# A change to a kernel

A Trainium2 kernel in raw Bass. Each change is traced through the code before it is run; then its result is given, and at the end why.

## The inputs

From the reference program:

~~~python
D_MODEL = 1024
BATCH = 1
SEQ = 512
DEPTH = 1
CHUNK = 64
MIX_WIDTH = D_MODEL
ATTN_WIDTH = MIX_WIDTH // 2
N_HEADS = 8
HEAD_DIM = ATTN_WIDTH // N_HEADS
POOL_WIDTH = MIX_WIDTH - ATTN_WIDTH
POOL_WINDOWS = (2, 4, 8, 16)
N_POOL_GROUPS = len(POOL_WINDOWS)
POOL_GROUP = POOL_WIDTH // N_POOL_GROUPS
IN_WIDTH = 3 * ATTN_WIDTH + N_HEADS + POOL_WIDTH
D_FF = -(-(8 * D_MODEL) // (3 * 256)) * 256
Q_BLOCK = 128
EPS = 1e-6
DEPTH_2 = 2
ROPE_THETA = 500000.0
NORM_EPS = 1e-6
N_MIXERS = 2
DA_HEADS = 8
DA_HEAD_DIM = D_MODEL // (2 * DA_HEADS)
DA_ROT = DA_HEAD_DIM // 4
MLA_HEADS = 16
MLA_Q_RANK = 384
MLA_KV_RANK = 256
MLA_NOPE = 64
MLA_ROPE = 32
MLA_V = 64
FFN_HIDDEN = 2816
CONV_WIDTH = 3
N_DA_LAYERS = (DEPTH_2 + N_MIXERS - 1) // N_MIXERS
N_MLA_LAYERS = DEPTH_2 // N_MIXERS
_drawn_inputs = setup_inputs
def setup_inputs(seed=0):
    out = dict(first_inputs(seed))
    for name, value in second_inputs(seed + 1).items():
        if name != "x":
            out[name + "_2"] = value
    return out
def setup_inputs(seed=0):
    import zlib
    import numpy as np
    out = dict(_drawn_inputs(seed))
    spreads = {}
    factors = {'attn_norm_g_2': 4.182,
     'ffn_norm_g_2': 6.633,
     'da_lam_q1_2': 8.0,
     'da_subln_g_2': 7.915,
     'mla_q_norm_g_2': 21.463,
     'mla_kv_norm_g_2': 23.728,
     'ffn_conv_b_2': 6.418,
     'final_norm_g_2': 32.286}
    for name, (base, spread) in spreads.items():
        noise = np.random.default_rng([zlib.crc32(name.encode()), seed]).standard_normal(out[name].shape)
        drawn = base * np.exp(spread * noise) if base else spread * noise
        out[name] = __import__('jax').numpy.asarray(drawn.astype(out[name].dtype))
    for name, factor in factors.items():
        out[name] = (out[name] * factor).astype(out[name].dtype)
    return out
~~~

## The kernel

This version passes the check below. Parts that the changes do not touch are left out, as marked.

~~~python
from contextlib import ExitStack
import concourse.bass as bass
from concourse import mybir
P = 128
S = 512
D = 1024
SLOT = 1024
FW = 528
EPS = 1e-6
PARTS = (range(0, 4), range(4, 8), range(8, 11))
BIG = float(2.0 ** 100)
F32 = mybir.dt.float32
# ... lines 13 to 16 left out
C_ID, C_MA, C_MC, C_ONE = 0, 128, 256, 384
# ... lines 18 to 23 left out
V_N1, V_N2, V_FG, V_AN, V_FN, V_PS, V_QN, V_KN, V_SL, V_CV = 0, 8, 16, 24, 40, 56, 60, 63, 65, 66
V_END = 66 + 352
LN_EXP = "natural_log_exp_and_others"
NT, NFS, NB, NRAW, NSP = 34, 9, 8, 2, 3
STN = 8
WAIT = "wait"
SIGNALS = {
# ... lines 31 to 37 stand in the diff
    "diag": {"dve": 1}, "over": {"pe": 1}, "over_copy": {"act": 1},
    "tok_qk": {"act": 1}, "tok_q": {"act": 1}, "tok_k": {"act": 1}, "tok_lat": {"act": 1}, "tok_f": {"act": 1},
    "rope": {"pool": 3}, "heads": {"pe": 1},
    "key_row": {"act": 1}, "score": {"pe": 1}, "max": {"dve": 1}, "exp": {"act": 1},
    "p_one": {"dve": 2}, "p_two": {"dve": 4}, "turn": {"pe": 1}, "value": {"pe": 1},
    "o_sq": {"act": 1}, "o_copy": {"act": 1}, "o_scale": {"dve": 1},
    "gate_in": {"dve": 2}, "gate_exp": {"act": 2}, "gate_log": {"dve": 1}, "gate_sum": {"pe": 1},
    "gate_base": {"dve": 1}, "gate_rows": {}, "gate_cq": {"act": 1},
    "scaled": {"dve": 1}, "silu": {"act": 1}, "tap2": {"act": 1}, "tap1": {"dve": 1}, "tap0": {"dve": 1},
    "prod": {"dve": 1}, "u_zero": {"pool": 1}, "window": {"pool": 1}, "ramp": {"pool": 1}, "less": {"dve": 1},
    "fg_cols": {"dve": 1}, "settle": {"dve": 1}, "lam_in": {"dve": 1}, "lam_exp": {"act": 1}, "lam": {"dve": 3},
# ... lines 49 to 53 left out
        self.kind = kind
# ... lines 55 to 57 left out
    done = turned = False
# ... lines 59 to 62 left out
        self.i, self.free, self.ready = i, [], []
class Ring:
    def __init__(self, n):
        self.fr = [Slot(i) for i in range(n)]
    def get(self):
        s = self.fr.pop(0)
        s.ready = []
        return s
    def put(self, s, *done):
        s.free = list(done)
        self.fr.append(s)
class Engine:
    def __init__(self, e):
        self.e, self.past = e, {}
    def wait_ge(self, sem, count):
        if self.past.get(id(sem), 0) < count:
            self.past[id(sem)] = count
            self.e.wait_ge(sem, count)
def counts(items):
    out = []
    for x in items:
        if isinstance(x, list):
            out += counts(x)
        elif x is not None:
            out.append(x)
    return out
LAG = {"pe": 100.0, "act": 40.0, "dve": 40.0, "pool": 120.0}
HIDDEN = {"pe": 0.0, "act": 85.0, "dve": 80.0, "pool": 0.0}
PATIENCE = {"pe": 100.0, "act": 60.0, "dve": 60.0, "pool": 0.0}
def width_of(ap):
    n = 1
    for x in ap.shape[1:]:
        n *= x
    return n
def takes(kind, eng, f):
    def mm(n):
        return max(110.0, n / 2.19)
    def act(n, cols=0):
        return 170.0 + 93.0 * cols + 0.83 * n
    def dve(n):
        return 150.0 + 1.04 * n
# ... lines 104 to 109 stand in the diff
            return 3 * mm(512)
        if kind == "score":
            return (3 if f["gate"] is None else 4) * mm((f["i"] + 1) * P) + 62
        if kind == "value":
            return 3 * sum(mm(n * P) for n in range(1, 5))
# ... lines 115 to 118 left out
        return {"gate_sum": 2500.0, "vec": 150.0}.get(kind, 440.0)
    if eng == "act":
        if kind in ("hi", "square"):
            return act(width_of(f["src"]), 0 if isinstance(f["scale"], float) else 1)
        if kind == "exp":
            return act(width_of(f["src"]), 1) + 290
        if kind == "tok_lat":
            return act(f["width"], 1)
        return {"whi": 1060.0, "tap2": 805.0, "silu": 625.0, "tok_qk": 890.0, "tok_q": 584.0, "tok_k": 482.0, "o_copy": 683.0,
                "key_row": 710.0, "root_exp": 450.0, "lat_sq": 660.0, "consts": 510.0, "vec": 220.0, "cvec": 470.0, "tok_f": 270.0,
                "gate_exp": 500.0, "lam_exp": 210.0}.get(kind, 600.0)
    if eng == "dve":
        if kind == "lo":
            n = width_of(f["src"])
            return dve(n) if f["scale"] is None else 1.45 * dve(n) if f["src"].shape[0] == P and n == S else 1.1 * dve(n)
        if kind == "max":
            return dve(width_of(f["src"]))
        if kind == "p_one":
            return 190.0 + 230 + 0.54 * width_of(f["p"])
        if kind == "p_two":
            return 420.0 + 440 + 1.55 * width_of(f["p1"])
        return {"wlo": 1273.0, "add": 682.0, "tap1": 743.0, "tap0": 743.0, "settle": 745.0, "diag": 880.0, "root_in": 165.0,
                "root_out": 760.0, "both_in": 370.0, "both_out": 370.0, "eighth": 170.0, "lam_in": 500.0, "lam": 500.0,
                "gate_in": 400.0, "gate_log": 190.0, "kv_mean": 170.0, "q_root": 170.0, "fg_cols": 160.0}.get(kind, 690.0)
    if kind == "rope":
        return 5000.0 if width_of(f["v1"]) == 256 else 2100.0
    return {"acc": 1595.0, "window": 1250.0, "kpe_copy": 1130.0, "k_zero": 520.0, "ramp": 220.0}.get(kind, 120.0)
def build(nc, a, out):
    with ExitStack() as ctx:
        def sb(name, shape, dt):
            return ctx.enter_context(nc.sbuf_tensor(name, shape, dt))
        def sem(name):
            return ctx.enter_context(nc.semaphore(name))
        XT = sb("XT", [P, 8, S], F32)
        RAW = sb("RAW", [P, NRAW, SLOT], F32)
        WH = sb("WH", [P, NSP, SLOT], F32R)
        WL = sb("WL", [P, NSP, SLOT], F32R)
        CN = sb("CN", [P, C_END], F32)
        RC = sb("RC", [P, 384], F32R)
        VEC = sb("VEC", [P, V_END], F32)
        TOK = sb("TOK", [P, 4, 672], F32)
        FS = sb("FS", [P, NFS, FW], F32)
        R = sb("R", [P, NT, S], F32R)
        KT = sb("KT", [P, 16, S], F32R)
        PT = sb("PT", [P, 2, 20 * P], F32R)
        SM = sb("SM", [P, 640], F32)
        BK = [ctx.enter_context(nc.psum_tensor(f"bk{i}", [P, S], F32)) for i in range(NB)]
        on = {f"{kind}_{eng}": sem(f"{kind}_{eng}") for kind, engs in SIGNALS.items() for eng in engs}
        s_raw = [sem(f"s_raw{i}") for i in range(NRAW)]
        s_x = [sem(f"s_x{i}") for i in range(4)]
        s_id, s_n1, s_cv, s_cn, s_st, s_tri, s_lm, s_c, s_fin = (sem(n) for n in (
            "s_id", "s_n1", "s_cv", "s_cn", "s_st", "s_tri", "s_lm", "s_c", "s_fin"))
        s_out = [sem(f"s_out{i}") for i in range(8)]
        IDN, ONES = CN[:, C_ID:C_ID + P], CN[:, C_ONE:C_ONE + P]
        IDR, MASK_C, MASK_H = RC[:, 0:P], RC[:, P:2 * P], RC[:, 2 * P:3 * P]
        def col(c):
            return VEC[:, c:c + 1]
        steps, made, newest = [], {}, {}
# ... lines 177 to 184 left out
        strands, ready_at, free_at = [], {}, dict.fromkeys(LAG, 0.0)
# ... lines 186 to 204 left out
        def step(kind, **fields):
            return kind, fields
# ... lines 207 to 214 left out
        serial, hot = [0], []
        def spawn(gen, rank=1):
            serial[0] += 1
            strands.append(Strand(gen, (rank, serial[0])))
            return strands[-1]
# ... lines 220 to 248 left out
        tiles, fsl, banks = Ring(NT), Ring(NFS), Ring(NB)
        taken = {"gemm": 0, "one": 0}
        cap = {"gemm": NB, "one": 4, "kept": 0}
        def bank(use="one"):
            while not banks.fr or taken[use] >= cap[use]:
                yield None
            taken[use] += 1
            b = banks.get()
            b.use = use
            return b
        def put_bank(b, *done):
            taken[b.use] -= 1
            banks.put(b, *done)
# ... lines 262 to 271 left out
        def fill(pair, n=0):
            while len(tiles.fr) < 2 + n:
                yield None
            pair.h, pair.l = tiles.get(), tiles.get()
            return pair
        queue = []
        def ticket():
            t = Group()
            queue.append(t)
            return t
        def fill_by(t, pairs):
            while queue[0] is not t:
                yield None
            for p in pairs:
                yield from fill(p, cap["kept"])
            queue.pop(0)
        def drop(pair, *done):
            tiles.put(pair.h, *done)
            tiles.put(pair.l, *done)
        def halves(dst_h, dst_l, src, after, scale=None, free=()):
            hi = yield step("hi", dst=dst_h, src=src, scale=1.0 if scale is None else scale, after=counts([*after, *free]))
            lo = yield step("lo", dst=dst_l, src=src, high=dst_h, scale=scale, after=[hi.act])
            return lo.dve
        def split_pair(pair, src, after, scale=None, rows=slice(0, P)):
            h, l = pair.h, pair.l
            lo = yield from halves(R[rows, h.i, :], R[rows, l.i, :], src, after, scale, h.free + l.free)
            pair.ready = [lo]
            return lo
        chunks = []
        def chunk(nk, width, *pieces):
            chunks.append((nk, width, pieces))
        def wap(w, r0, nk, c0, cw):
            return w[r0:r0 + nk * P, c0:c0 + cw].rearrange("(t p) c -> p t c", p=P)
        w_in, w_out = a["w_in"][0], a["w_out"][0]
        w_gate, w_up, w_down = a["w_gate"][0], a["w_up"][0], a["w_down"][0]
# ... lines 307 to 315 stand in the diff
                    chunk(n, 264, (0, wap(w, k * P, n, vo + g * 256, 256)), (256, wap(w, k * P, n, extra, 8)))
            else:
                for k in (0, 4):
                    chunk(4, 256, (0, wap(w, k * P, 4, vo + g * 256, 256)))
        def plan_rows(w, r0, nk):
            for c in (0, 512):
                for k in range(0, nk, 2):
                    chunk(2, 512, (0, wap(w, r0 + k * P, 2, c, 512)))
        def plan_last_rows(w, r0):
            for k in (0, 1):
                chunk(1, 1024, (0, wap(w, r0 + k * P, 1, 0, 1024)))
        def plan_ffn(part, pieces, down):
            for fb in PARTS[part]:
                for k in range(0, 8, 2):
# ... lines 330 to 336 stand in the diff
        plan_rows(w_out, 0, 2)
        chunk(4, 128, (0, a["w_pool"][0].rearrange("g c d -> c g d")))
        plan_rows(w_out, 512, 4)
        plan_last_rows(w_out, 256)
        for part in range(len(PARTS)):
            plan_ffn(part, ((w_gate, 0), (w_up, 0)), w_down)
        for g in range(4):
            plan_qk(qkv, g, 0, 1024)
# ... lines 345 to 367 left out
        landed, lands, w_split, w_low, w_used = [], {}, {}, {}, {}
        raw_cnt = [0] * NRAW
        for n, (nk, width, pieces) in enumerate(chunks):
            raw_cnt[n % NRAW] += 16 * len(pieces)
            landed.append(raw_cnt[n % NRAW])
        at, wires = [0], [0.0]
        def coming(n, t):
            nk, width, _ = chunks[n]
            wires[0] = max(wires[0], t) + nk * width * P * 4 / 190.0
            ready_at[id(s_raw[n % NRAW]), landed[n]] = wires[0] + 2500.0
        def high_weights(which):
            for n in which:
                while n >= NSP and n - NSP not in w_used or n >= NRAW and n not in lands:
                    yield None
                free = [w_used[n - NSP]] if n >= NSP else []
                w_split[n] = yield step("whi", n=n, after=[(s_raw[n % NRAW], landed[n]), *free])
        def low_weights(which):
            for n in which:
                while n not in w_split:
                    yield None
                st = w_split[n]
                lo = w_low[n] = yield step("wlo", n=n, after=[st.act])
                if n + NRAW < len(chunks):
                    emit("load", n=n + NRAW, of=lo)
                    lands[n + NRAW] = True
                    coming(n + NRAW, at_time(lo.dve))
        def weights():
            n = at[0]
            at[0] += 1
            while n not in w_low:
                yield None
            return n, chunks[n][0], w_low[n].dve
        def newest_use():
            return w_used[at[0] - 1]
        def gemm_f(X, nk_total, nm, evict, m0=0):
            bk, k = [None] * nm, 0
            while k < nk_total:
                n, nk, split = yield from weights()
                xs = [X[k + j] for j in range(nk)]
                while any(x.ready is None for x in xs):
# ... lines 408 to 418 left out
        def gemm_t(X, nk_total, width, evict):
            bk, k = [None] * 4, 0
            while k < nk_total:
                n, nk, split = yield from weights()
# ... lines 423 to 425 left out
                for t in range(4):
# ... lines 427 to 432 left out
                    if k + nk == nk_total:
                        spawn(evict(t, bk[t], st.pe))
                k += nk
        def root(x, n, inv_d, after):
            v, l, y, c, o = (small(n) for _ in range(5))
            st = yield step("root_in", x=x, v=v, inv_d=inv_d, after=counts(after))
# ... lines 439 to 441 left out
        class Norm:
            rooted = spread = b = None
            shut, uses, squared = False, 0, None
            def __init__(self, g=0, split=True, cols=None, sq_cols=None, bc=True, inv_d=1.0 / D, scaled=False):
                self.inv_d, self.bcast, self.scaled = inv_d, bc, scaled
                self.cols, self.sq_cols, self.g, self.split = cols, sq_cols, g, split
                self.sums = [None, None]
# ... lines 449 to 456 stand in the diff
                    spawn(self.square(f, 1), 2)
            def make(self, f):
                yield from fill(self.X[f])
                sc = self.cols[:, f:f + 1] if self.cols is not None else col(self.g + f)
                yield from split_pair(self.X[f], XT[:, f, :], x_done[f], sc)
            def square(self, f, which):
                sc = 1.0 if which == 0 else self.sq_cols[:, f:f + 1]
                s = yield from fslot()
                sq = yield step("square", dst=FS[:, s.i, 0:S], src=XT[:, f, :], scale=sc, after=counts([x_done[f], s.free]))
                self.squared = sq.act
                if self.sums[which] is None:
                    self.sums[which] = (s, sq.act)
                else:
# ... lines 470 to 473 left out
                    st = yield step("acc", acc=FS[:, acc.i, 0:S], x=FS[:, s.i, 0:S], after=counts([before, sq.act]))
                    self.sums[which] = (acc, st.pool)
                    fsl.put(s, st.pool)
                self.whole[which] += 1
            def total(self):
                r = self
                n = 2 if r.sq_cols is not None else 1
# ... lines 481 to 528 left out
        x_done = [[] for _ in range(8)]
# ... lines 530 to 542 left out
        def last_residual(O, nxt):
            ws, add = [], add_x(nxt)
            for ms in (range(6), range(6, 8)):
                bk = {}
                for k in (0, 1):
                    if len(ws) == k:
                        ws.append((yield from weights()))
                    n, _, split = ws[k]
                    while O[k].ready is None:
                        yield None
                    for m in ms:
                        if k == 0:
                            bk[m] = yield from bank("gemm")
                        st = yield step("gemm_f", n=n, m=m, bank=bk[m].i, xs=[(O[k].h.i, O[k].l.i)], start=k == 0, stop=k == 1,
                                        after=counts([split, O[k].ready, *(bk[m].free if k == 0 else [])]))
                        if k == 1:
                            spawn(add(m, bk[m], st.pe))
                    if m == 7:
                        w_used[n] = st.pe
            for pair in O:
                drop(pair, newest_use())
        def landing(s, t):
            ready_at[id(s), 16] = t
            return (s, 16)
# ... lines 567 to 606 stand in the diff
            put_bank(b, st.act)
            flags.vec = True
        def constants():
            while any(x.ready is None for x in N.X):
                yield None
            yield from vectors(V_N2, 66)
            fsl.put(stg[0], newest["act"])
            yield step("consts", after=[(s_cn, 16)])
            flags.consts = True
            b = yield from bank()
            st = yield step("cvec", bank=b.i, src=FS[0:88, stg[1].i, 0:4 * P], after=counts(b.free))
# ... lines 618 to 630 stand in the diff
        def turn_heads(c0, width, n, after, ups, put):
            b = yield from bank()
            st = yield step("heads", bank=b.i, c0=c0 + n * width, width=width, after=counts([b.free, after]))
            ups.append(st.pe)
            done = yield from put(n, BK[b.i], st.pe)
            put_bank(b, *done)
        def q_tiles(rows, Q):
            def put(n, bank, done):
                lo = yield from split_pair(Q[n], bank[0:rows, :], [done], rows=slice(0, rows))
                return [lo]
            return put
        def k_tiles(base):
            def put(n, bank, done):
                parts, his = [(base + (2 * n + x) * 2, slice(64 * x, 64 * x + 64)) for x in (0, 1)], []
                for i, r in parts:
                    st = yield step("hi", dst=KT[r, i, :], src=bank[r, :], scale=1.0, after=counts([done, kfree[i], kfree[i + 1]]))
                    his.append(st.act)
                for (i, r), hi in zip(parts, his):
                    st = yield step("lo", dst=KT[r, i + 1, :], src=bank[r, :], high=KT[r, i, :], scale=None, after=[hi])
                    kready[i] = [st.dve]
                return [st.dve]
            return put
        def k_tiles64(base):
            def put(n, bank, done):
                i = base + 2 * n
                while i not in lat.k:
                    yield None
                lo = yield from halves(KT[0:64, i, :], KT[0:64, i + 1, :], bank[0:64, :], [done], None, kfree[i] + kfree[i + 1])
                kready[i] = [lo, lat.k[i]]
                return [lo]
            return put
        def attention(groups, kind, lag):
# ... lines 663 to 667 left out
            state.scored = state.turned = state.headed = 0
# ... lines 669 to 741 left out
            def values(n):
# ... lines 743 to 747 left out
                pair = G.O[h if kind == "da" else h // 2]
# ... lines 749 to 762 left out
                O = BK[b.i]
# ... lines 764 to 782 left out
                else:
                    rows = slice(64 * odd, 64 * odd + 64)
# ... lines 785 to 825 left out
        def qkv_group(G, g, N, kind, spent, prior=None, before=None, between=None):
# ... lines 827 to 889 left out
        def gates():
# ... lines 891 to 908 left out
            cut = yield from split_pair(c, BK[b.i][0:8, :], [st.pe], rows=slice(0, 8))
# ... lines 910 to 966 left out
        def mix():
            n, nk, split = yield from weights()
# ... lines 969 to 1040 left out
        def settle(N):
# ... lines 1042 to 1047 left out
        def lam_sums():
            s = yield from fslot()
            emit("lam_load", i=s.i, after=counts(s.free))
            ready_at[id(s_lm), 64] = free_at["dve"] + 4000.0
            ls, subg = small(4), small(1)
            st = yield step("lam_in", i=s.i, ls=ls, after=[(s_lm, 64)])
            fsl.put(s, st.dve)
            st = yield step("lam_exp", ls=ls, after=[st.dve])
            st = yield step("lam", ls=ls, subg=subg, after=[st.act])
            for G in Gs:
                G.nlam, G.subg = ls[:, 3:4], subg
# ... lines 1059 to 1119 left out
        def mla_group(G, g, prior, before):
# ... lines 1121 to 1165 left out
            for n in range(4):
                spawn(turn_k(n))
                spawn(turn_q(n))
# ... lines 1169 to 1173 left out
            if g == 3:
                for pair in CX:
                    drop(pair, newest_use())
        fgg = small(8)
        def products():
            cap["gemm"], cap["kept"] = 5, 3
            spawn(gates(), 0)
            yield from qkv_group(A0, 0, N, "fg", False)
            attention([A0, A1], "fg", 2)
            yield from qkv_group(A1, 1, N, "fg", False, A0)
# ... lines 1184 to 1189 stand in the diff
            yield from residual(MX, 4)
            N2 = Norm(g=V_N2)
            spawn(gates_over())
            cap["gemm"] = 6
            yield from last_residual(A1.O, N2)
            st = yield step("fg_cols", dst=fgg, after=[])
            cap["gemm"], cap["kept"] = NB, 0
            last = Group()
            def da_norm():
                last.n = Norm(cols=fgg, sq_cols=VEC[:, V_FG:V_FG + 8])
                return last.n
# ... lines 1201 to 1207 stand in the diff
                prior, before = (Gs[g - 1] if g else A1), (Gs[g - 2] if g > 1 else None)
                yield from qkv_group(Gs[g], g, ND, "da", g == 3, prior, before, first_part() if g == 2 else None)
            for g in (1, 2):
                yield from till(Gs[g])
                yield from residual(Gs[g].O, 2)
            N3 = Norm(g=V_FN)
            cap["gemm"] = 6
            yield from last_residual(Gs[3].O, N3)
            cap["gemm"] = NB
# ... lines 1217 to 1221 left out
            cap["gemm"] = 5
# ... lines 1223 to 1255 left out
        def one_out(NL, t, c, g):
# ... lines 1257 to 1261 left out
            put_bank(b, st.dve)
            emit("out_store", t=t, c=c, src=FS[:, o.i, 0:S], after=[st.dve])
            fsl.put(o, (s_out[2 * t + c], 16))
        spawn(products(), 3)
        run()
        assert at[0] == len(chunks)
        def sync_program(e):
            w = Engine(e)
            def load(n):
                nk, width, pieces = chunks[n]
                dst = RAW[:, n % NRAW, 0:nk * width].rearrange("p (t c) -> p t c", c=width)
                for o, src in pieces:
                    e.dma_start(dst[:, :, o:o + src.shape[2]], src).then_inc(s_raw[n % NRAW], 16)
            x = a["x"][0]
            xq = x.rearrange("(t p) c -> p t c", p=P)
# ... lines 1277 to 1284 stand in the diff
            for name in ("norm1_g", "norm2_g", "final_g", "attn_norm_g_2", "ffn_norm_g_2", "pool_scale", "mla_q_norm_g_2",
                         "mla_kv_norm_g_2", "da_subln_g_2"):
                v = a[name].rearrange("(t p) -> t p", p=P) if name == "final_g" else a[name].rearrange("l (t p) -> (l t) p", p=P)
                if r0:
                    e.dma_start(FS[r0:r0 + v.shape[0], stg[0].i, 0:P], v).then_inc(s_st, 16)
                r0 += v.shape[0]
# ... lines 1291 to 1297 left out
            for st in steps:
                if st.kind == "load":
# ... lines 1300 to 1307 left out
                elif st.kind == "gate_rows":
                    for done in st.after:
                        w.wait_ge(*done)
                    for r0, src, dst in st.rows:
                        e.dma_start(FS[r0:29 + r0:4, dst, 0:S], R[0:8, src, :].bitcast(F32)).then_inc(s_c, 16)
# ... lines 1313 to 1317 left out
                elif st.kind == "fin_load":
                    for done in st.after:
                        w.wait_ge(*done)
                    for c in (0, 1):
                        src = a["final_norm_g_2"][512 * c:512 * c + 512].partition_broadcast(P)
                        e.dma_start(FS[:, st.at[c], 0:S], src).then_inc(s_fin, 16)
# ... lines 1324 to 1330 left out
        def tensor_program(e):
# ... lines 1332 to 1339 left out
            for st in steps:
                k = st.kind
                if k == "gemm_f":
# ... lines 1343 to 1347 left out
                    for j, (xh, xl) in enumerate(st.xs):
                        mm = three(BK[st.bank][:, :], wh[:, j, m:m + P], wl[:, j, m:m + P], R[:, xh, :], R[:, xl, :],
                                   st.start and j == 0, st.stop and j == top)
                    mm.then_inc(on["gemm_f_pe"], 1)
                elif k == "gemm_t":
                    for done in st.after:
                        w.wait_ge(*done)
                    nk, width, _ = chunks[st.n]
                    t, top = slice(st.t * P, st.t * P + P), len(st.xs) - 1
                    wh, wl = (x[:, st.n % NSP, 0:nk * width].rearrange("p (t c) -> p t c", c=width) for x in (WH, WL))
                    dst = BK[st.bank][:, 0:st.width]
                    for j, (xh, xl) in enumerate(st.xs):
                        e.matmul(dst, R[:, xh, t], wh[:, j, :], start=st.start and j == 0, stop=False)
                        e.matmul(dst, R[:, xl, t], wh[:, j, :], start=False, stop=False)
                        mm = e.matmul(dst, R[:, xh, t], wl[:, j, :], start=False, stop=st.stop and j == top)
                    mm.then_inc(on["gemm_t_pe"], 1)
                elif k == "mix":
                    for done in st.after:
# ... lines 1366 to 1371 stand in the diff
                    for t in range(4):
                        mm = turn(BK[st.bank][:, t * P:t * P + P], st.src[t])
                    mm.then_inc(on["x_turn_pe"], 1)
                elif k == "vec":
                    for done in st.after:
                        w.wait_ge(*done)
                    turn(BK[st.bank][:, 0:st.hi], st.src, CN[0:st.hi, C_ID:C_ID + st.hi]).then_inc(on["vec_pe"], 1)
                elif k == "cvec":
# ... lines 1380 to 1382 left out
                    for n in range(4):
                        mm = turn(BK[st.bank][:, 88 * n:88 * n + 88], st.src[:, n * P:n * P + P], CN[0:88, C_ID:C_ID + 88])
                    mm.then_inc(on["cvec_pe"], 1)
# ... lines 1386 to 1388 left out
                elif k == "sums":
                    for done in st.after:
                        w.wait_ge(*done)
                    for n, x in enumerate(st.xs):
                        for t in range(4):
                            mm = e.matmul(BK[st.bank][:, 4 * n + t:4 * n + t + 1], x[:, t * P:t * P + P], ONES[:, 0:1],
                                          start=True, stop=True)
                    mm.then_inc(on["sums_pe"], 1)
                elif k == "over":
                    for done in st.after:
                        w.wait_ge(*done)
                    for t in range(4):
                        mm = e.matmul(BK[st.bank][:, t * P:t * P + P], ONES, st.src[:, t * P:t * P + P], start=True, stop=True)
                    mm.then_inc(on["over_pe"], 1)
                elif k == "heads":
                    for done in st.after:
                        w.wait_ge(*done)
                    for t in range(4):
                        mm = turn(BK[st.bank][0:st.width, t * P:t * P + P], TOK[:, t, st.c0:st.c0 + st.width])
                    mm.then_inc(on["heads_pe"], 1)
# ... lines 1409 to 1421 left out
                elif k == "turn":
                    for done in st.after:
                        w.wait_ge(*done)
                    for j in range(st.i + 1):
                        o = (st.i - j if st.odd else j) * P
                        mm = turn(BK[st.bank][:, o:o + P], st.src[:, j * P:j * P + P])
                    mm.then_inc(on["turn_pe"], 1)
                elif k == "value":
                    for done in st.after:
                        w.wait_ge(*done)
                    for j, (vh, vl, o) in enumerate(st.vs):
                        g0, n = (5 * (3 - j) if st.odd else 6 * j + 1) * P, (4 - j) * P
                        mm = three(BK[st.bank][:, j * P:S], R[:, vh, o:o + P], R[:, vl, o:o + P], PT[:, 0, g0:g0 + n],
                                   PT[:, 1, g0:g0 + n], j == 0, j == 3)
                    mm.then_inc(on["value_pe"], 1)
                elif k == "gate_sum":
# ... lines 1438 to 1440 left out
                    for n in range(4):
                        mm = e.matmul(BK[st.bank][0:8, n * P:S], st.lf[:, 8 * n:8 * n + 8], st.tri[:, 0:S - n * P],
                                      start=n == 0, stop=n == 3)
                    mm.then_inc(on["gate_sum_pe"], 1)
                elif k == "out_turn":
                    for done in st.after:
                        w.wait_ge(*done)
                    for f in range(4):
                        mm = turn(BK[st.bank][:, f * P:f * P + P], XT[:, 4 * st.c + f, st.t * P:st.t * P + P])
                    mm.then_inc(on["out_turn_pe"], 1)
        def vector_program(e):
# ... lines 1452 to 1454 left out
            for st in steps:
# ... lines 1456 to 1462 left out
                elif k == "lo":
                    for done in st.after:
                        w.wait_ge(*done)
                    high = st.high.bitcast(F32)
                    if st.scale is None:
                        e.tensor_tensor(st.dst, st.src, high, ALU.subtract).then_inc(on["lo_dve"], 1)
                    else:
                        times_add(st.dst, st.src, st.scale, high, ALU.mult, ALU.subtract).then_inc(on["lo_dve"], 1)
                elif k == "add":
                    for done in st.after:
                        w.wait_ge(*done)
                    e.tensor_tensor(XT[:, st.m, :], BK[st.bank][:, :], XT[:, st.m, :], ALU.add).then_inc(on["add_dve"], 1)
                elif k == "x_copy_v":
                    for done in st.after:
                        w.wait_ge(*done)
                    e.tensor_copy(XT[:, st.f, :], BK[st.bank][:, :]).then_inc(on["x_copy_v_dve"], 1)
# ... lines 1479 to 1483 left out
                elif k == "root_in":
                    for done in st.after:
                        w.wait_ge(*done)
                    e.tensor_scalar(st.v, st.x, st.inv_d, EPS, ALU.mult, ALU.add).then_inc(on["root_in_dve"], 1)
                elif k == "root_out":
# ... lines 1489 to 1494 left out
                    e.tensor_scalar(st.c, st.c, -0.5, 1.5, ALU.mult, ALU.add).then_inc(on["root_out_dve"], 1)
# ... lines 1496 to 1519 left out
                elif k == "max":
                    for done in st.after:
                        w.wait_ge(*done)
                    e.tensor_reduce(st.dst, st.src, AX.X, ALU.max, negate=True).then_inc(on["max_dve"], 1)
# ... lines 1524 to 1529 left out
                elif k == "p_two":
# ... lines 1531 to 1538 left out
                    times_add(st.p1, st.p1, st.rz[:, 0:1], st.p2, ALU.mult, ALU.add).then_inc(on["p_two_dve"], 1)
# ... lines 1540 to 1543 left out
                elif k == "gate_in":
# ... lines 1545 to 1548 left out
                    e.tensor_tensor(z3, f3, st.bf.unsqueeze(1).to_broadcast([P, 4, 8]), ALU.add).then_inc(on["gate_in_dve"], 1)
# ... lines 1550 to 1555 left out
                elif k == "gate_base":
                    for done in st.after:
                        w.wait_ge(*done)
                    e.tensor_scalar(st.dst, XT[:, 0, :], 0.0, CN[:, st.c:st.c + 1], ALU.mult, ALU.add).then_inc(on["gate_base_dve"], 1)
# ... lines 1560 to 1563 left out
                elif k == "tap1":
                    for done in st.after:
                        w.wait_ge(*done)
                    times_add(st.dst, st.src, st.c, st.dst, ALU.mult, ALU.add).then_inc(on["tap1_dve"], 1)
                elif k == "tap0":
                    for done in st.after:
                        w.wait_ge(*done)
                    times_add(st.dst, st.src, st.c, st.dst, ALU.mult, ALU.add).then_inc(on["tap0_dve"], 1)
# ... lines 1572 to 1581 left out
                elif k == "settle":
                    for done in st.after:
                        w.wait_ge(*done)
                    times_add(XT[:, st.f, :], XT[:, st.f, :], col(V_FG + st.f), st.bc, ALU.mult, ALU.mult).then_inc(on["settle_dve"], 1)
# ... lines 1586 to 1592 left out
                elif k == "lam":
# ... lines 1594 to 1597 left out
                    e.tensor_scalar(st.ls[:, 3:4], st.ls[:, 2:3], -0.2, None, ALU.add).then_inc(on["lam_dve"], 1)
                    e.tensor_scalar(st.subg, col(V_SL), 0.8, None, ALU.mult).then_inc(on["lam_dve"], 1)
# ... lines 1600 to 1614 left out
        def scalar_program(e):
# ... lines 1616 to 1620 left out
            e.dma_start(FS[0:8, stg[0].i, 0:P], a["norm1_g"].rearrange("l (t p) -> (l t) p", p=P)).then_inc(s_n1, 16)
            e.preload_act_table_set(LN_EXP)
            for at_step, st in enumerate(steps):
                k = st.kind
                if k == "whi":
                    nk, width, _ = chunks[st.n]
                    r, s, m = st.n % NRAW, st.n % NSP, nk * width
                    w.wait_ge(s_raw[r], landed[st.n])
# ... lines 1629 to 1631 left out
                elif k == "hi":
                    for done in st.after:
                        w.wait_ge(*done)
                    e.activation(st.dst, st.src, ACT.Copy, scale=st.scale).then_inc(on["hi_act"], 1)
                elif k == "x_copy_a":
                    for done in st.after:
                        w.wait_ge(*done)
                    e.activation(XT[:, st.f, :], BK[st.bank][:, :], ACT.Copy).then_inc(on["x_copy_a_act"], 1)
                elif k == "vec":
                    w.wait_ge(*st.pe)
                    e.activation(VEC[:, st.lo:st.hi], BK[st.bank][:, st.lo:st.hi], ACT.Copy).then_inc(on["vec_act"], 1)
# ... lines 1643 to 1651 left out
                elif k == "square":
                    for done in st.after:
                        w.wait_ge(*done)
                    e.activation(st.dst, st.src, ACT.Square, scale=st.scale).then_inc(on["square_act"], 1)
                elif k == "root_exp":
# ... lines 1657 to 1660 left out
                    e.activation(st.y, st.l, ACT.Exp, scale=-0.5).then_inc(on["root_exp_act"], 1)
# ... lines 1662 to 1665 left out
                elif k == "tok_qk":
# ... lines 1667 to 1669 left out
                    e.activation(TOK[:, st.t, 256:512], BK[st.bank][:, 256:512], ACT.Copy, scale=st.rk).then_inc(on["tok_qk_act"], 1)
                elif k == "tok_q":
                    for done in st.after:
                        w.wait_ge(*done)
                    e.activation(TOK[:, st.t, 0:384], BK[st.bank][:, 0:384], ACT.Copy, scale=st.r).then_inc(on["tok_q_act"], 1)
                elif k == "tok_k":
# ... lines 1676 to 1678 left out
                    e.activation(dst, st.src, ACT.Copy, scale=st.r).then_inc(on["tok_k_act"], 1)
                elif k == "tok_lat":
# ... lines 1681 to 1683 left out
                    e.activation(dst, BK[st.bank][:, 0:st.width], ACT.Copy, scale=st.r).then_inc(on["tok_lat_act"], 1)
                elif k == "tok_f":
                    for done in st.after:
                        w.wait_ge(*done)
                    e.activation(st.dst, st.src, ACT.Copy, scale=st.r).then_inc(on["tok_f_act"], 1)
                elif k == "key_row":
# ... lines 1690 to 1692 left out
                    e.activation(st.dst, st.src, ACT.Copy, scale=sel).then_inc(on["key_row_act"], 1)
                elif k == "exp":
                    for done in st.after:
                        w.wait_ge(*done)
                    e.activation(st.dst, st.src, ACT.Exp, scale=1.0, bias=st.bias, accum_out=st.z).then_inc(on["exp_act"], 1)
# ... lines 1698 to 1701 left out
                elif k == "o_copy":
                    for done in st.after:
                        w.wait_ge(*done)
                    e.activation(st.dst, BK[st.bank][:, :], ACT.Copy, scale=st.scale).then_inc(on["o_copy_act"], 1)
                elif k == "gate_exp":
                    for done in st.after:
                        w.wait_ge(*done)
                    e.activation(st.e1, st.e1, ACT.Exp, scale=-1.0).then_inc(on["gate_exp_act"], 1)
# ... lines 1710 to 1721 left out
                elif k == "tap2":
                    for done in st.after:
                        w.wait_ge(*done)
                    e.activation(st.dst, st.src, ACT.Identity, scale=st.scale, bias=st.bias).then_inc(on["tap2_act"], 1)
# ... lines 1726 to 1739 left out
        def gpsimd_program(e):
            w = Engine(e)
            before = None
            for st in steps:
                k = st.kind
                if k == "k_zero":
                    e.memset(KT[st.lo:st.lo + 64, st.i, :].bitcast(F32), 0.0).then_inc(on["k_zero_pool"], 1)
# ... lines 1747 to 1751 left out
                elif k == "acc":
                    for done in st.after:
                        w.wait_ge(*done)
                    e.tensor_tensor(st.acc, st.acc, st.x, ALU.add).then_inc(on["acc_pool"], 1)
                elif k == "rope":
# ... lines 1757 to 1765 left out
                    e.tensor_tensor(st.v2, st.v2, st.t1, ALU.add).then_inc(on["rope_pool"], 1)
# ... lines 1767 to 1770 left out
                elif k == "window":
                    for done in st.after:
                        w.wait_ge(*done)
                    e.tensor_tensor(st.dst, st.x, st.y, ALU.add).then_inc(on["window_pool"], 1)
# ... lines 1775 to 1778 left out
                elif k == "kpe_copy":
# ... lines 1780 to 1782 left out
                    e.tensor_copy(KT[64:96, st.i:st.i + 2, :], KT[64:96, 0:2, :].bitcast(F32)).then_inc(on["kpe_copy_pool"], 1)
# ... lines 1784 to 1836 left out
~~~

## The check

Each version is built for the chip and then run in the instruction-level simulator with its race detector on. The run must end, and the outputs must be finite and agree with the reference within bounds. A version can fail by a data race, a semaphore race, a deadlock, NaN or inf, wrong values, a read of memory that it has not written, or a refusal by the build. The simulator fills memory that was never written with NaN and refuses most reads of bytes that still belong to an earlier tile.

## Change 1, to the kernel above

~~~diff
--- before.py
+++ after.py
@@ -31,7 +31,7 @@
     "load": {}, "tri_load": {}, "bf_load": {}, "lam_load": {}, "fin_load": {}, "out_store": {},
     "whi": {"act": 1}, "wlo": {"dve": 1}, "hi": {"act": 1}, "lo": {"dve": 1},
     "gemm_f": {"pe": 1}, "gemm_t": {"pe": 1}, "mix": {"pe": 1}, "add": {"dve": 1},
-    "x_turn": {"pe": 1}, "x_copy_a": {"act": 1}, "x_copy_v": {"dve": 1},
+    "warm": {"pe": 1}, "x_turn": {"pe": 1}, "x_copy_a": {"act": 1}, "x_copy_v": {"dve": 1},
     "vec": {"pe": 1, "act": 1}, "cvec": {"pe": 1, "act": 1}, "consts": {"act": 1}, "k_zero": {"pool": 1},
     "square": {"act": 1}, "acc": {"pool": 1}, "sums": {"pe": 1}, "root_in": {"dve": 1}, "root_exp": {"act": 2}, "root_out": {"dve": 4},
     "eighth": {"dve": 1}, "both_in": {"dve": 2}, "both_out": {"dve": 2},
@@ -104,6 +104,8 @@
     if eng == "pe":
         if kind == "gemm_f":
             return 3 * len(f["xs"]) * mm(512)
+        if kind == "warm":
+            return mm(512)
         if kind == "gemm_t":
             return 3 * len(f["xs"]) * mm(f["width"])
         if kind == "mix":
@@ -307,9 +309,11 @@
         qkv, da_o = a["da_w_qkv_2"][0], a["da_w_o_2"][0]
         m_in, uq, ukv, m_o = a["mla_w_in_2"][0], a["mla_w_uq_2"][0], a["mla_w_ukv_2"][0], a["mla_w_o_2"][0]
         up2, dn2 = a["ffn_w_up_2"], a["ffn_w_down_2"]
-        def plan_qk(w, g, qo, ko):
-            for k in range(0, 8, 2):
-                chunk(2, 512, (0, wap(w, k * P, 2, qo + g * 256, 256)), (256, wap(w, k * P, 2, ko + g * 256, 256)))
+        def plan_qk(w, g, qo, ko, nks=(2, 2, 2, 2)):
+            k = 0
+            for n in nks:
+                chunk(n, 512, (0, wap(w, k * P, n, qo + g * 256, 256)), (256, wap(w, k * P, n, ko + g * 256, 256)))
+                k += n
         def plan_v(w, g, vo, extra):
             if extra:
                 for k, n in ((0, 3), (3, 3), (6, 2)):
@@ -330,7 +334,7 @@
                     chunk(2, 512, *[(256 * n, wap(w, k * P, 2, o + 256 * fb, 256)) for n, (w, o) in enumerate(pieces)])
             plan_rows(down, PARTS[part][0] * 256, 2 * len(PARTS[part]))
         for g in (0, 1):
-            plan_qk(w_in, g, 0, 512)
+            plan_qk(w_in, g, 0, 512, (2, 2, 2, 2) if g else (1, 1, 2, 2, 2))
             plan_v(w_in, g, 1024, 1536 if g == 0 else 0)
         for k in range(0, 8, 2):
             chunk(2, 512, (0, wap(w_in, k * P, 2, 1544, 512)))
@@ -449,8 +453,8 @@
                 self.whole = [0, 0]
                 self.X = [Pair() for _ in range(8)] if split else []
                 spawn(self.total(), 0)
-            def feed(self, f):
-                if self.split:
+            def feed(self, f, made=False):
+                if self.split and not made:
                     spawn(self.make(f))
                 spawn(self.square(f, 0), 2)
                 if self.sq_cols is not None:
@@ -567,40 +571,51 @@
         stg = [fsl.get() for _ in range(2)]
         xs2 = [fsl.get() for _ in range(4)]
         k_zeros = [emit("k_zero", lo=64 if hh % 2 == 0 else 0, i=s * 8 + hh * 2 + x).pool
-                   for s in range(2) for hh in range(4) for x in range(2)]
+                   for s in range(2) for hh in (1, 0, 3, 2) for x in range(2)]
         kfree = [[k_zeros[-1]] for _ in range(16)]
         kready = [None] * 16
         tok_free = []
         assert [x.i for x in xs2] == list(range(xs2[0].i, xs2[0].i + 4))
         for q in range(4):
-            landing(s_x[q], (5000.0, 8500.0, 12000.0, 13500.0)[q])
-        coming(0, 1700.0)
-        coming(1, 5500.0)
+            landing(s_x[q], (5000.0, 7800.0, 9300.0, 10800.0)[q])
+        landing(s_n1, 4000.0)
+        coming(0, 0.0)
+        coming(1, 0.0)
+        ready_at[id(s_raw[0]), landed[0]], ready_at[id(s_raw[1]), landed[1]] = 5700.0, 6400.0
+        wires[0] = 9000.0
         N = Norm(g=V_N1, scaled=True)
         flags = Group()
         flags.consts = flags.vec = flags.conv = False
+        def warm():
+            st, i = None, 2
+            b = yield from bank("gemm")
+            while not made.get("gemm_t_pe", 0):
+                st = yield step("warm", bank=b.i, i=i, after=[k_zeros[0]])
+            kfree[i].append(st.pe)
+            put_bank(b, st.pe)
         def x_in(f):
             c = f // 4
-            while c and not flags.vec:
-                yield None
             b = yield from bank()
             src = [TOK[:, t, f * P:f * P + P] if c == 0 else FS[:, xs2[t].i, (f - 4) * P:(f - 3) * P] for t in range(4)]
-            st = yield step("x_turn", bank=b.i, src=src, after=counts([b.free, (s_x[f // 2], 16)]))
+            turned = yield step("x_turn", bank=b.i, src=src, after=counts([b.free, (s_x[f // 2], 16)]))
             if f < 4:
-                tok_free.append(st.pe)
+                tok_free.append(turned.pe)
             if f == 7:
                 for x in xs2:
-                    fsl.put(x, st.pe)
-            if f % 2:
-                st = yield step("x_copy_a", f=f, bank=b.i, after=[st.pe])
-                x_done[f] = [st.act]
-            else:
-                st = yield step("x_copy_v", f=f, bank=b.i, after=[st.pe])
-                x_done[f] = [st.dve]
-            put_bank(b, *x_done[f])
+                    fsl.put(x, turned.pe)
+            spawn(x_copy(f, b, turned.pe))
             while not flags.vec:
                 yield None
-            N.feed(f)
+            yield from fill(N.X[f])
+            cut = yield from split_pair(N.X[f], BK[b.i][:, :], [turned.pe], col(V_N1 + f))
+            while not x_done[f]:
+                yield None
+            put_bank(b, cut, *x_done[f])
+            cap["one"] = 4
+        def x_copy(f, b, turned):
+            st = yield step("x_copy_a" if f % 2 else "x_copy_v", f=f, bank=b.i, after=[turned])
+            x_done[f] = [st.act if f % 2 else st.dve]
+            N.feed(f, made=True)
         def vectors(lo, hi):
             b = yield from bank()
             st = yield step("vec", bank=b.i, src=FS[0:hi, stg[0].i, 0:P], lo=lo, hi=hi, after=counts([b.free, (s_n1 if lo == 0 else s_st, 16 if lo == 0 else 128)]))
@@ -618,13 +633,15 @@
             put_bank(b, st.act)
             fsl.put(stg[1], st.act)
             flags.conv = True
+        spawn(vectors(0, V_N2), 0)
+        spawn(warm(), 4)
+        cap["one"] = 3
         for f in range(8):
             spawn(x_in(f), 0)
-        spawn(vectors(0, V_N2), 0)
         spawn(constants(), 1)
-        spawn(high_weights(range(1)), 0)
-        spawn(low_weights(range(1)), 0)
-        hot += [spawn(high_weights(range(1, len(chunks))), 2), spawn(low_weights(range(1, len(chunks))), 2)]
+        spawn(high_weights(range(2)), 0)
+        spawn(low_weights(range(2)), 0)
+        hot += [spawn(high_weights(range(2, len(chunks))), 2), spawn(low_weights(range(2, len(chunks))), 2)]
         ptfree = [[], []]
         ST = small(STN * 8)
         kset = [0]
@@ -1184,6 +1201,7 @@
             yield from gemm_f(N.X, 8, 4, ev_pool(N))
             N.free_x(newest_use())
             N.shut = True
+            spawn(lam_sums())
             yield from till(A0)
             yield from residual(A0.O, 2)
             yield from mix()
@@ -1201,7 +1219,6 @@
             yield from ffn(N2, value_plain, da_norm)
             ND = last.n
             spawn(settle(ND))
-            spawn(lam_sums())
             cap["gemm"] = 5
             attention(Gs, "da", 3)
             for g in range(4):
@@ -1277,8 +1294,8 @@
             second = FS[:, xs2[0].i:xs2[0].i + 4, :]
             e.dma_start(TOK[:, :, 0:256], xq[:, :, 0:256]).then_inc(s_x[0], 16)
             load(0)
+            load(1)
             e.dma_start(TOK[:, :, 256:512], xq[:, :, 256:512]).then_inc(s_x[1], 16)
-            load(1)
             e.dma_start(second[:, :, 0:256], xq[:, :, 512:768]).then_inc(s_x[2], 16)
             e.dma_start(second[:, :, 256:512], xq[:, :, 768:1024]).then_inc(s_x[3], 16)
             r0 = 0
@@ -1366,6 +1383,10 @@
                         w.wait_ge(*done)
                     wh, wl = (x[:, st.n % NSP, st.m * P:st.m * P + P] for x in (WH, WL))
                     three(BK[st.bank][:, :], wh, wl, R[:, st.x[0], :], R[:, st.x[1], :], True, True).then_inc(on["mix_pe"], 1)
+                elif k == "warm":
+                    for done in st.after:
+                        w.wait_ge(*done)
+                    e.matmul(BK[st.bank][:, :], KT[0:64, st.i, 0:P], KT[0:64, st.i, :], start=True, stop=True).then_inc(on["warm_pe"], 1)
                 elif k == "x_turn":
                     for done in st.after:
                         w.wait_ge(*done)
~~~

### Trace

1. The diff, hunk by hunk.
   - `SIGNALS`: adds `warm` and the semaphore `warm_pe`.
   - `takes`: adds the time of `warm`.
   - `plan_qk`: takes piece sizes `nks`. Group 0 gets (1, 1, 2, 2, 2).
   - `feed`: `made=True` skips `make`.
   - Start block: memset order hh = 1, 0, 3, 2, new time estimates, `warm()`, and `x_in` splitting `N.X[f]` from the PSUM bank with the XT copy in its own strand `x_copy`.
   - Spawns: `vectors` first, `warm` at rank 4, `cap["one"] = 3`, first weight ranges of 2.
   - `lam_sums` is spawned earlier.
   - Sync: `load(1)` goes before the second x quarter.
   - PE: the `warm` matmul is added.

2. Weight plan. For g = 0, k runs 0, 1, 2, 4, 6 with n = 1, 1, 2, 2, 2, which covers 8. For g = 1, k runs 0, 2, 4, 6. A chunk of one row block fills 512 of the 1024 elements of a slot. `gemm_t` takes `chunks[n][0]` and ends when k reaches 8. `landed` is computed from `n % NRAW`, 32 per two-piece chunk, so chunks 0, 2, 4 on slot 0 wait for 32, 64, 96. The shifted parity is carried by the same formula everywhere.

3. Loads. Chunks 0 and 1 are loaded in the sync preamble. `low_weights(range(2))` emits loads 2 and 3 after `wlo` 0 and 1. The long strand starts at 2, where `n >= NRAW and n not in lands` holds it until load 2 exists. At n = 3, `n - NSP not in w_used` asks for chunk 0's use. Does slot 0 get load 4 before load 2? No: load 4 follows `wlo` 2, which follows `whi` 2, which waits for `landed[2]`. Each RAW slot has its own semaphore and one chunk in flight.

4. What `warm` reads. The first `k_zero` is s = 0, hh = 1, x = 0: `lo=0`, `i=2`, so it zeroes `KT[0:64, 2, :]`. The matmul reads `KT[0:64, 2, 0:P]` and `KT[0:64, 2, :]`, exactly those bytes, after `k_zeros[0]`. The last trip of the list is s = 1, hh = 2, x = 1, and `k_zeros[-1]` still stands for the end of the memsets. Shapes: stationary [64, 128], moving [64, 512], output [128, 512], one 2 KiB bank, both operands starting at partition 0. Legal.

5. Who writes these bytes after `warm`? The first k tiles at i = 2 come from n = 0, x = 1, whose rows are `slice(64, 128)`, disjoint from 0:64. `k_tiles64` writes rows 0:64 much later. `kfree[i].append(st.pe)` adds the last `warm`. If that list is replaced by a later PE reader, matmuls complete in program order by the Trainium skill's TensorE page, so the later reader covers `warm`.

6. `warm`'s bank. It does not list `b.free`. Can it get a used bank? Rank 0 strands take one bank for `vectors` and two for `x_in` under cap 3. The ring pops from the front and puts at the back, so the next of eight banks is fresh. The scheduler's body is left out, but five unused banks stand before any returned one. The bank goes back with the last `warm_pe`, and its next user waits for it.

7. Does the loop end? It stops on `made.get("gemm_t_pe", 0)`. The lines that fill `made` are left out; the names in `on` have the form `kind_eng`. `gemm_t` needs one bank for its first step. At most 4 "one" banks and `warm`'s make 5, leaving 3, so that step can be emitted. The later cap 5 allows `warm` plus four.

8. Could `x_in` starve `vectors`? Each `x_in` holds its bank until `flags.vec`. `vectors` is spawned first at the same rank, so it holds one of the three and sets the flag on its own. Two turns go ahead, and a third starts when the vector bank returns. `x_in` then waits for `x_done[f]`, which `x_copy` sets with no new bank. No cycle appears.

9. Split from PSUM. `hi` is an ACT copy with a [P, 1] scale. `lo` is `times_add` with one PSUM input (`src`) and one SBUF input (`high`), legal for VectorE. The scale is `col(V_N1 + f)`, as `make` used, and the bank holds the same fp32 values that XT receives, so the values are equal. `split_pair` sets `ready`. The bank goes back with `put_bank(b, cut, *x_done[f])`: `cut` follows `hi`, and `x_done` covers the copy. No later PE write can pass a reader.

10. Two engines on that bank. For f = 0, `x_copy_v` on DVE and `hi` on ACT both wait only for `turned.pe`. For f = 1, `x_copy_a` on ACT can overlap `lo` on DVE. Nothing printed orders these pairs. The Trainium skill's PSUM page says that even a ScalarE read with a VectorE read on one bank and quadrant collides on the chip. Is it a race of contents? Both only read, and the sole writer is ordered before both, so the data cannot change with order. Whether the check's detector counts overlapping reads is not printed. This stays the open risk.

11. VEC. `hi` reads the column that `vec` wrote on ACT, and its `after` is only `[turned.pe]`. The skill's VectorE page warns of a stale ScalarE `scale` only for an accumulator output with no semaphore, and this is close to that. The replaced split's `after` also named only `x_done[f]`. The code behind `step` and the tail of the scalar program are left out, so a wait there cannot be judged. `flags.vec` keeps program order. The exposure for f = 0 is not new, though `x_copy_a` steps no longer precede it for certain.

12. XT users. `square` waits for `x_done[f]`. `root_in` comes after the squares through PE, so DVE steps behind it are ordered after the XT copies. `gate_base` reads `XT[:, 0, :]`; its `after` is left out.

13. Removed wait `while c and not flags.vec`: turns 4 to 7 read `xs2` under `s_x[2]` and `s_x[3]`, each waited for at 16. They never read VEC. The slots return after turn 7; PE order covers turns 4 to 6 if they are emitted first, as spawn order suggests.

14. `lam_sums`. It needs `col(V_SL)`, column 65, from `vectors(V_N2, 66)`, which starts once all of `N.X` is ready; the products need the same tiles and five gemms before this spawn. `ls` and `subg` must live until the DA part. `small` is left out, but `ST` and `fgg` come from it and live across the kernel, so it does not recycle. Its FS slot is freed after `lam_in`.

15. Weighing. The weight chunks, warm operands, bank lifetimes and values close on printed lines. The riskiest new access is the split's read of `BK[b.i]` beside the XT copy. The line `put_bank(b, cut, *x_done[f])` closes its write hazard, and only overlapping reads remain. The forecast is a pass, with a reported bank conflict as the most likely alternative.

Verdict before the run: it passes the check (chance of passing: 69 in 100).

### Result

The version failed with a data race.

~~~text
PsumBankConflict: PSUM bank conflict (core 0): Activation READ(bk1) and the earlier DVE READ(bk1) both use PSUM bank 1, partitions 0-31, and nothing orders them: the earlier instruction is DVE instruction #1 and engine Activation is only synchronized with DVE instructions through #0.
Prior Instruction I-11069 : DVE TensorCopy wait:S[x_turn_pe]>=1 out=[dt.float32@XT_set:[[4096, 128], [1, 512]]] in=[dt.float32@bk1_set:[[512, 128], [1, 512]]]  update:S[x_copy_v_dve]++1
Current Instruction I-15184 : ACT Activation wait:S[x_turn_pe]>=1 out=[dt.float32r@R_set+6144:[[17408, 128], [1, 512]]] in=[dt.float32@bk1_set:[[512, 128], [1, 512]], 0, dt.float32@VEC_set:[[418, 128], [1, 1]], 0] func=ActivationFunctionType.Copy  update:S[hi_act]++1
~~~

## Trying a fix

Step 10 found it: on `bk1`, `x_copy_v` (DVE #1) and the split's `hi` both wait only for `x_turn_pe` >= 1. Odd f has the mirrored pair, `x_copy_a` and `lo`. The repair must put the copy before the PSUM split; naming `x_done[f]` mends both.

~~~diff
--- before.py
+++ after.py
@@ -608,7 +608,7 @@
                 yield None
             yield from fill(N.X[f])
-            cut = yield from split_pair(N.X[f], BK[b.i][:, :], [turned.pe], col(V_N1 + f))
             while not x_done[f]:
                 yield None
+            cut = yield from split_pair(N.X[f], BK[b.i][:, :], [turned.pe, *x_done[f]], col(V_N1 + f))
             put_bank(b, cut, *x_done[f])
             cap["one"] = 4
~~~

For even f, `hi` waits for the DVE copy and `lo` for `hi`. For odd f, `hi` waits for the ACT copy, so `lo` follows both. `x_copy` needs no bank, so waiting for `x_done[f]` adds no cycle. The split still reads PSUM. The remaining risk is a fault hidden by this one, such as the VEC scale read or the warm matmul's bank; neither looks likely enough to outweigh a pass. Chance of passing: 80 in 100.

The patched version passed the check.

The run confirms that with `x_done[f]` in the split's `after` no conflict is reported; the patched version was not run on a chip. It cures the fault for even and odd f and keeps the PSUM split, but gives up the overlap of copy and split. The copy did not have to come first, as the try says: any order between the two readers would do. The message reports only the even pair. For odd f, `lo` waits for `hi`, and ScalarE runs its queue in order, so `lo` and `x_copy_a` are unordered only where `hi` is emitted before `x_copy_a`; the scheduler that decides this is left out. Splitting from `XT` would also do, at the cost of that part of the change. The run does not test `warm` or the VEC read alone.

## Why change 1 failed

The rule comes from the check's message and the Trainium skill's PSUM page: accesses of one bank and quadrant by two engines must be ordered, even when both only read. In the starting kernel the copy alone read the bank, and the split read `XT[:, f, :]` after `x_done[f]`.

On a chip, overlapping reads by ScalarE and VectorE raise `PSUM_COLLISION`, status 1004, with mostly wrong data. Whether these two overlap in time was not run.

The trace in hindsight. Step 10 found the exact pair and then let it go: "the data cannot change with order" and "Whether the check's detector counts overlapping reads is not printed". The first is false on the chip. The second is true of the printed text, but it was no ground for forecasting a pass. The PSUM page, which the step itself cites, says that colliding readers mostly get wrong data and that the guard must be by bank and quadrant. The result shows that the check reports such a pair of reads and counts it as a data race.

Step 15 repeated the error by saying that "only overlapping reads remain", and by resting on `put_bank(b, cut, *x_done[f])`, which orders later users and not the two readers.

Step 11's question, `hi` reading VEC on ScalarE, stays open: the patched version adds `x_done[f]` to the split's `after`, which names the copy and not `vec`. No message reports a fault there, and a simulator pass does not settle it for a chip. The bank counts of step 6 agree with `bk1`.

To carry over. When a change makes a second engine read or write a PSUM bank and quadrant that another engine uses, check that a semaphore chain orders the two accesses with each other, even when both are reads. A shared wait on the writer, or a bank release that waits for both, does not do so.
